# A change to a kernel

A Trainium2 kernel in Tile. Each change is traced through the code before it is run; then its result is given, and at the end why.

## The inputs

From the reference program:

~~~python
D_MODEL = 1024
BATCH = 1
SEQ = 1024
DEPTH = 1
N_META = 16
BLOCK = 128
HEAD_DIM = 64
ROPE_THETA = 10000.0
EPS = 1e-6
NEG_INF = -1e30
SA_HEADS = 8
SA_KV_HEADS = 1
TOPK_MAX = 256
IDX_HEADS = 4
IDX_DIM = 64
SW_HEADS = 8
SW_KV_HEADS = 2
WINDOW = 128
D_FF = 2816
IN_SIZES = (
    SA_HEADS * HEAD_DIM,
    SA_KV_HEADS * HEAD_DIM,
    SA_KV_HEADS * HEAD_DIM,
    IDX_HEADS * IDX_DIM,
    IDX_DIM,
    IDX_HEADS,
    SW_HEADS * HEAD_DIM,
    SW_KV_HEADS * HEAD_DIM,
    SW_KV_HEADS * HEAD_DIM,
    D_MODEL,
    D_MODEL,
)
IN_WIDTH = int(sum(IN_SIZES))
IN_SPLITS = tuple(int(v) for v in np.cumsum(IN_SIZES)[:-1])
kernel_name = "hybrid_dsa_swa_sink_macaron_meta"
_drawn_inputs = setup_inputs
def setup_inputs(seed: int = 0) -> dict:
    key = jax.random.key(seed)
    ks = jax.random.split(key, 20)
    f32 = jnp.float32
    nrm = lambda k, shape, fan_in: jax.random.normal(k, shape, f32) * (fan_in ** -0.5)
    gain = lambda k, shape: 1.0 + 0.01 * jax.random.normal(k, shape, f32)
    L = DEPTH
    return {
        "x": jax.random.normal(ks[0], (BATCH, SEQ, D_MODEL), f32),
        "meta_tokens": jax.random.normal(ks[1], (N_META, D_MODEL), f32),
        "norm_ffn1": gain(ks[2], (L, D_MODEL)),
        "w_ffn1_gate": nrm(ks[3], (L, D_MODEL, D_FF), D_MODEL),
        "w_ffn1_up": nrm(ks[4], (L, D_MODEL, D_FF), D_MODEL),
        "w_ffn1_down": nrm(ks[5], (L, D_FF, D_MODEL), D_FF),
        "norm_mix": gain(ks[6], (L, D_MODEL)),
        "w_in": nrm(ks[7], (L, D_MODEL, IN_WIDTH), D_MODEL),
        "sinks": 0.5 * jax.random.normal(ks[8], (L, SW_HEADS), f32),
        "w_branch_sparse": nrm(ks[9], (L, SA_HEADS * HEAD_DIM, D_MODEL), SA_HEADS * HEAD_DIM),
        "w_branch_swa": nrm(ks[10], (L, SW_HEADS * HEAD_DIM, D_MODEL), SW_HEADS * HEAD_DIM),
        "w_out": nrm(ks[11], (L, D_MODEL, D_MODEL), D_MODEL),
        "norm_ffn2": gain(ks[12], (L, D_MODEL)),
        "w_ffn2_gate": nrm(ks[13], (L, D_MODEL, D_FF), D_MODEL),
        "w_ffn2_up": nrm(ks[14], (L, D_MODEL, D_FF), D_MODEL),
        "w_ffn2_down": nrm(ks[15], (L, D_FF, D_MODEL), D_FF),
        "norm_final": gain(ks[16], (D_MODEL,)),
    }
def setup_inputs(seed=0):
    import zlib
    import numpy as np
    out = dict(_drawn_inputs(seed))
    spreads = {}
    factors = {'norm_ffn1': 8.0, 'norm_mix': 8.0, 'sinks': 8.0, 'norm_ffn2': 8.0, 'norm_final': 5.712}
    for name, (base, spread) in spreads.items():
        noise = np.random.default_rng([zlib.crc32(name.encode()), seed]).standard_normal(out[name].shape)
        drawn = base * np.exp(spread * noise) if base else spread * noise
        out[name] = __import__('jax').numpy.asarray(drawn.astype(out[name].dtype))
    for name, factor in factors.items():
        out[name] = (out[name] * factor).astype(out[name].dtype)
    return out
~~~

## The kernel

This version passes the check below. Parts that the changes do not touch are left out, as marked.

~~~python
import heapq
import re
from contextlib import ExitStack
import numpy as np
import concourse.bass as bass
import concourse.tile as tile
from concourse import mybir
from concourse._compat import with_exitstack
F16 = mybir.dt.float16
F32 = mybir.dt.float32
I32 = mybir.dt.int32
U16 = mybir.dt.uint16
AF = mybir.ActivationFunctionType
ALU = mybir.AluOpType
P = 128
D = 1024
KD = D // P
SEQ = 1024
META = 16
T = META + SEQ
DFF = 2816
NF = DFF // P
NB = SEQ // P
HD = 64
TOPK = 256
ORDERED = {mybir.EngineType.PE, mybir.EngineType.DVE, mybir.EngineType.Activation, mybir.EngineType.Pool}
NEG = -1e30
MARK = -3e38
EPS = 1e-6
BYTES = {F16: 2, F32: 4, I32: 4, U16: 2}
WS = 256.0
HS = 0.25
HW = (528, 512)
HS0 = (0, 528, 1040)
SUB_ALL = (((0, 272), (272, 528)), ((0, 512),))
SUB_TOK = (((0, 512),), ((0, 512),))
F_GROUPS = ((0, 6), (6, 12), (12, 18), (18, 22))
class View:
    def __init__(self, base, ops, shape, dt):
        self.base, self.ops, self.shape, self.dt = base, ops, tuple(shape), dt
    def _with(self, op, shape, dt=None):
        return View(self.base, self.ops + (op,), shape, dt or self.dt)
    def __getitem__(self, idx):
        ops = self.ops or (("box", idx),)
        shape = np.broadcast_to(np.int8(0), self.shape)[idx].shape
        return View(self.base, ops + (lambda x: x[idx],), shape, self.dt)
    def rearrange(self, pattern, **sizes):
        def groups(text):
            return [(a or b).split() for a, b in re.findall(r"\(([^)]*)\)|(\S+)", text)]
        left, right = (groups(side) for side in pattern.split("->"))
        size = dict(sizes)
        for names, n in zip(left, self.shape):
            known = int(np.prod([size[a] for a in names if a in size] or [1]))
            for a in names:
                if a not in size:
                    size[a] = n // known
        shape = [int(np.prod([size[a] for a in names])) for names in right]
        return self._with(lambda x: x.rearrange(pattern, **sizes), shape)
    def bitcast(self, dt):
        n = self.shape[-1] * BYTES[self.dt] // BYTES[dt]
        return self._with(lambda x: x.bitcast(dt), self.shape[:-1] + (n,), dt)
    def to_broadcast(self, shape):
        return self._with(lambda x: x.to_broadcast(shape), shape)
# ... lines 64 to 78 left out
    def get(self):
        x = self.base.real()
        for op in self.ops:
            if not isinstance(op, tuple):
                x = op(x)
        return x
class Lazy(View):
    def __init__(self, shape, dt, make, key, bufs, whole):
        View.__init__(self, self, (), shape, dt)
        self.make, self.key, self.bufs, self.whole = make, key, bufs, whole
        self.made = None
        self.live = False
        self.seen = []
        self.first = None
        self.uses, self.till = [], 0.0
    def real(self):
        if self.made is None:
            self.made = self.make()
        return self.made
TABLES = {AF.Sqrt: 0, AF.Silu: 1, AF.Exp: 2, AF.Tanh: 2, AF.Sign: 2}
def overlap(a, b):
    return a is None or b is None or all(x0 < y1 and y0 < x1 for (x0, x1), (y0, y1) in zip(a, b))
class Engine:
    def __init__(self, plan, name, real):
        self.__dict__.update(plan=plan, name=name, real=real)
    def __getattr__(self, op):
        return lambda *a, **k: self.plan.add(self, op, a, k)
class Plan:
    def __init__(self, nc, tc):
        self.nc, self.tc, self.on = nc, tc, False
        for name, real in (("tensor", "PE"), ("vector", "DVE"), ("scalar", "ACT"), ("gpsimd", "POOL"), ("sync", "SP")):
            setattr(self, name, Engine(self, real, getattr(nc, name)))
        self.items, self.old = [], []
        self.shift = 0
    def tile(self, pool, shape, dt, tag, name, bufs, psum=False):
        t = Lazy(shape, dt, lambda: pool.tile(shape, dt, tag=tag, name=name, bufs=bufs), (id(pool), tag), bufs, psum)
        if not self.on:
            t.real()
        return t
# ... lines 118 to 157 left out
        busy, done = self.cost(engine.name, op, outs, ins)
        if engine.name == "ACT" and "accum_out" in kw:
            busy, done = busy + 0.1, done + 0.19
        deps, new = set(), []
# ... lines 162 to 183 left out
    def start(self):
        self.on = True
    def run(self, keep=(), margin=0.25, early=0.0):
# ... lines 187 to 191 left out
        ready = [0.0] * count
        dies = [[] for _ in range(count)]
        queues, free = {}, {}
        tiles = {}
# ... lines 196 to 221 left out
        def settle(i):
            e = items[i][0].name
            heapq.heappush(future[e], (ready[i], items[i][8], i))
        def grant(key):
            q, f = queues.get(key, ()), free[key]
            while q and f:
                i, b = q.pop()
                t = min(f)
                f.remove(t)
                ready[i] = max(ready[i], t)
                waits[i] -= 1
                if not waits[i]:
                    settle(i)
        for i in range(count):
            if not waits[i]:
                settle(i)
        for key in list(queues):
            grant(key)
        while len(order) < count:
# ... lines 241 to 266 left out
            if e == "SP":
                size = done - 2.2
                wire[0] = max(wire[0], t + 1.5) + size
                end = wire[0] + 1.2
            when[i] = t
            order.append(i)
            for j in users[i]:
                f = items[j][0].name
                lag = 0.04 if f == e else 0.07 + (margin if f == "PE" else 0.0)
                at = t if f == e == "PE" else end + lag
                ready[j] = max(ready[j], at)
                waits[j] -= 1
                if not waits[j]:
                    settle(j)
            for b in dies[i]:
                b.left, b.till = b.left - 1, max(b.till, end + 0.1)
                if b.key in free and not b.left:
                    free[b.key].append(b.till)
                    grant(b.key)
        self.on = False
        self.log = [(when[i], items[i]) for i in order]
        give = lambda x: x.get() if isinstance(x, View) else x
# ... lines 289 to 292 left out
        for b in tiles.values():
            b.seen, b.first, b.uses, b.till = [], None, [], 0.0
        self.items, self.old = [], []
        return max(clock.values())
def blocks_of(subs):
    out = []
    for c0, c1 in subs:
        if (c1 - c0) % P:
            out.append((c0, c0 + META))
            c0 += META
        while c0 < c1:
            out.append((c0, c0 + P))
            c0 += P
    return out
@with_exitstack
def layer_kernel(ctx: ExitStack, tc: tile.TileContext, xT, gains, wgu1, wd1, win, wvi, wbs, wbw, wout,
                 wgu2, wd2, sinks, rope, m_swa0, m_swa, m_sp0, eye, out):
    nc = Plan(tc.nc, tc)
    cst = ctx.enter_context(tc.tile_pool(name="cst", bufs=1))
    big = ctx.enter_context(tc.tile_pool(name="big", bufs=1))
    dram = ctx.enter_context(tc.tile_pool(name="dram", bufs=1, space=bass.MemoryType.DRAM))
    ph = {}
    def new(pool, shape, dt, tag=None, name=None, bufs=1):
        return nc.tile(pool, shape, dt, tag or name, name, bufs, pool is ph.get("ps"))
    def open_phase(name):
        ph["stack"] = ExitStack()
        ph["sb"] = ph["stack"].enter_context(tc.tile_pool(name="sb" + name, bufs=1))
        ph["ps"] = ph["stack"].enter_context(
            tc.tile_pool(name="ps" + name, bufs=1, space=bass.MemoryType.PSUM))
        ph["mix"] = name == "mix"
    def close_phase():
        ph["stack"].close()
    def hp(shape, dt, name):
        return new(big, shape, dt, tag="hp", name=name, bufs=36)
    def ntmp(name):
        return new(big, [P, 528], F32, tag="nt", name=name, bufs=2)
    def tmp(shape, dt, name):
        return new(big, shape, dt, tag="late", name=name, bufs=8)
    atmp = tmp
    def mcst(shape, dt, name, bufs=1):
        return new(ph["sb"], shape, dt, tag=name, name=name, bufs=bufs)
    def mmps(name):
        return new(ph["ps"], [P, 512], F32, tag="mm", name=name, bufs=3)
    def qkps(name):
        return new(ph["ps"], [P, 512], F32, tag="qk", name=name, bufs=2)
    def trps(name):
        if not ph["mix"]:
            return new(ph["ps"], [P, ph["S"], 512], F32, tag="w", name=name, bufs=8 // ph["S"])[:, 0, :]
        return new(ph["ps"], [P, 512], F32, tag="tr", name=name, bufs=2)
    def small(w, name):
        pool = cst if name.startswith("n_") else ph["sb"]
        return new(pool, [P, w], F32, tag=name, name=name, bufs=2)
    def ptile(name):
        return new(ph["sb"], [P, T], F32, tag="P", name=name, bufs=3)
    open_phase("ffn1")
    ph["S"] = 2
    nc.start()
    h = [[hp([P, HW[x]], F32, "h") for _ in range(KD)] for x in range(2)]
    CUT = 272
    for k in range(KD):
        nc.sync.dma_start(h[0][k][:, :CUT], xT[k][:, :CUT])
    g_all = new(cst, [P, 4, KD], F32, name="g_all")
    nc.sync.dma_start(g_all, gains)
    ident = new(cst, [P, P], F32, name="ident")
    nc.sync.dma_start(ident, eye)
    ones = new(cst, [P, 1], F32, name="ones")
    nc.vector.memset(ones, 1.0)
    def load_raw(src, n):
        st = new(big, [P, 1024], F32, tag="wst", name="wst", bufs=2)
        nc.sync.dma_start(st[:, :n], src)
        return st
    def split_w(sp, st, n):
        nc.scalar.activation(sp[:, 0, :n], st[:, :n], AF.Copy, scale=WS)
        nc.vector.scalar_tensor_tensor(sp[:, 1, :n], st[:, :n], WS, sp[:, 0, :n],
                                       op0=ALU.mult, op1=ALU.subtract)
    def wsp_tile():
        return new(big, [P, 2, 1024], F16, tag="wsp", name="wsp", bufs=4)
    def load_w(src, n, st=None):
        if st is None:
            st = load_raw(src, n)
        sp = wsp_tile()
        nc.shift = -300
        split_w(sp, st, n)
        nc.shift = 0
        return sp
    def mm3(ps, w, wcols, xt, xcols, start, stop):
        nc.tensor.matmul(ps, w[:, 0, wcols], xt[:, 0, xcols], start=start, stop=False)
        nc.tensor.matmul(ps, w[:, 0, wcols], xt[:, 1, xcols], start=False, stop=False)
        nc.tensor.matmul(ps, w[:, 1, wcols], xt[:, 0, xcols], start=False, stop=stop)
    def proj(ps, w, u, c0, c1):
        nk = len(u)
        for k in range(nk):
            mm3(ps, w, slice(k * P, (k + 1) * P), u[k], slice(c0, c1), k == 0, k == nk - 1)
    def square_into(k, hk, acc):
        w = hk.shape[1]
        if k == 0:
            nc.scalar.activation(acc[:, :w], hk, AF.Square)
        else:
            sq = ntmp("sq")
            nc.scalar.activation(sq[:, :w], hk, AF.Square)
            nc.vector.tensor_add(acc[:, :w], acc[:, :w], sq[:, :w])
    def new_acc():
        return new(big, [P, 528], F32, tag="acc", name="acc", bufs=2)
    def norm_stats(acc, subs):
        bl = blocks_of(subs)
        nb = len(bl)
        ps = trps("nsum")
        for j, (b0, _) in enumerate(bl):
            nc.tensor.matmul(ps[:, j:j + 1], acc[:, b0:b0 + P], ones, start=True, stop=True)
        a = small(8, "n_a")
        nc.vector.tensor_scalar(a[:, :nb], ps[:, :nb], 1.0 / D, EPS, op0=ALU.mult, op1=ALU.add)
        r = small(8, "n_r")
        nc.scalar.activation(r[:, :nb], a[:, :nb], AF.Sqrt)
        nc.vector.reciprocal(r[:, :nb], r[:, :nb])
        e = small(8, "n_e")
        newton(r[:, :nb], e[:, :nb], a[:, :nb])
        return r
    def newton(r, e, a):
        nc.vector.scalar_tensor_tensor(e, r, -0.5, r, op0=ALU.mult, op1=ALU.mult)
        nc.vector.tensor_mul(e, e, a)
        nc.vector.scalar_tensor_tensor(r, e, 1.5, r, op0=ALU.add, op1=ALU.mult)
    def norm_bcast(r, subs):
        bl = blocks_of(subs)
        res = []
        for s0, s1 in subs:
            ps = trps("nbc")
            for j, (b0, b1) in enumerate(bl):
                if s0 <= b0 < s1:
                    nc.tensor.matmul(ps[:, b0 - s0:b1 - s0], r[:, j:j + 1].to_broadcast([P, P]),
                                     ident[:, :b1 - b0], start=True, stop=True)
            res.append((s0, s1, ps))
        return res
    def fpage(shape, dt, name):
        return new(ph["sb"], shape, dt, tag="fp", name=name, bufs=19)
    def ftmp(name):
        return new(ph["sb"], [P, 528], F32, tag="ft", name=name, bufs=6)
    def fbtmp(name):
        return new(ph["sb"], [P, 528], F32, tag="fb", name=name, bufs=5)
    def wide(name):
        return new(ph["ps"], [P, ph["S"], 512], F32, tag="w", name=name, bufs=8 // ph["S"])
    def norm_u(r, hs, gi, subs, keep=False, saved=None):
        width = hs[0].shape[1]
        u = [hp([P, 2, width], F16, "u") for _ in range(KD)]
        rb = hp([P, width], F32, "rb") if keep else None
        for s0, s1, ps in norm_bcast(r, subs):
            w = s1 - s0
            for k in (range(KD) if saved is None else (0, 4, 1, 5, 2, 6, 3, 7)):
                if saved is not None and k % 4 < 2:
                    t = saved[k] = ftmp("un")
                else:
                    t = ntmp("un")
                nc.vector.scalar_tensor_tensor(t[:, :w], hs[k][:, s0:s1], g_all[:, gi, k:k + 1], ps[:, :w],
                                               op0=ALU.mult, op1=ALU.mult)
                nc.scalar.activation(u[k][:, 0, s0:s1], t[:, :w], AF.Copy)
                nc.vector.tensor_sub(u[k][:, 1, s0:s1], t[:, :w], u[k][:, 0, s0:s1])
            if keep:
                nc.scalar.activation(rb[:, s0:s1], ps[:, :w], AF.Copy)
        return (u, rb) if keep else u
    def ffn(u, rb, hs, gi, wgu, wd, other_half, passes, saved, before_passes):
        S = ph["S"]
# ... lines 453 to 455 left out
        vb = lambda t: t[:, :512].rearrange("p (s w) -> p s w", s=S)
        def split_x(dst, src):
            nc.scalar.activation(dst[:, 0, :], src, AF.Copy)
            nc.vector.tensor_sub(dst[:, 1, :], src, dst[:, 0, :])
        def new_hid(x):
            made[0] += 1
            shape = [P, 2, hs[x][0].shape[1]]
            if made[0] <= 8:
                return tmp(shape, F16, "hid")
            if made[0] <= 11:
                return fpage(shape, F16, "hid")
            if made[0] <= 19:
                return hp(shape, F16, "hid")
            return new(big, shape, F16, tag="nt", name="hid", bufs=2)
        made = [0]
        def halves_of(x):
            if x == 0:
                return [(s, s * wa, (s + 1) * wa) for s in range(S)]
            return [(0, 0, 512)]
        def plain(ps, w, tiles, x):
            for s, c0, c1 in halves_of(x):
                proj(ps[:, s, :c1 - c0], w, tiles, c0, c1)
        def pview(ps, x):
            return ps[:, :, :wa] if x == 0 else ps[:, 0:1, :512]
        def tview(t, x):
            return va(t) if x == 0 else t[:, None, :512]
# ... lines 482 to 503 left out
        def combine(a1, b1, a2, b2, t1):
            nc.gpsimd.tensor_sub(vb(t1), vb(b1), va(a1)[:, :, :wb])
            nc.gpsimd.tensor_sub(vb(b1), vb(b2), vb(b1))
            nc.gpsimd.tensor_sub(va(a1)[:, :, :wb], vb(b2), vb(t1))
            nc.gpsimd.tensor_sub(va(a2), va(a2), va(a1))
            return t1, a1, b1, a2
        WT = (512, S * wa, 512, S * wa)
        def make_t():
            res = [[], [], [], []]
            def gained(t, x, k):
                n = hs[x][k].shape[1]
                nc.vector.scalar_tensor_tensor(t[:, :n], hs[x][k], g_all[:, gi, k:k + 1], rb[x],
                                               op0=ALU.mult, op1=ALU.mult)
                return t
# ... lines 518 to 531 left out
        def product(ps, w, off, tiles, stride, n, start, stop):
            nk = len(tiles)
            for k in range(nk):
                wc = slice(off + k * P, off + (k + 1) * P)
                for j, (a, y) in enumerate(((0, 0), (0, 1), (1, 0))):
                    for s in range(S):
                        nc.tensor.matmul(ps[:, s, :n], w[:, a, wc], tiles[k][:, y, s * stride:s * stride + n],
                                         start=start and k == 0 and j == 0, stop=stop and k == nk - 1 and j == 2,
                                         skip_group_check=True)
        def sums(s1, s2, s3, s4, a11, a12, a21, a22):
            nc.vector.tensor_add(s1, a21, a22)
            nc.vector.tensor_sub(s2, s1, a11)
            nc.vector.tensor_sub(s3, a11, a21)
            nc.vector.tensor_sub(s4, a12, s2)
        def parts_of(x1, x2, x3, x4, n):
            return (x1, 0), (x1, n), (x2, 0), (x2, n), (x3, 0), (x3, n), (x4, 0)
        def high(sp, st, n):
            nc.scalar.activation(sp[:, 0, :n], st[:, :n], AF.Copy, scale=WS)
        def low(sp, st, n):
            nc.vector.scalar_tensor_tensor(sp[:, 1, :n], st[:, :n], WS, sp[:, 0, :n],
                                           op0=ALU.mult, op1=ALU.subtract)
        def sum_tiles():
            return [new(ph["sb"], [P, 1024], F32, tag="wS", name=n_, bufs=2) for n_ in ("sa", "sb")]
        def late_tiles():
            return (new(ph["sb"], [P, 2, 1024], F16, tag="ws", name="x3", bufs=2),
                    new(ph["sb"], [P, 2, 512], F16, tag="w4", name="x4", bufs=2))
        def wide_weights(src1, src2):
            r1 = load_raw(src1, 1024)
            r2 = load_raw(src2, 1024)
            x1 = wsp_tile()
            split_w(x1, r1, 1024)
            sa, sb = sum_tiles()
            lo, hi = slice(0, 512), slice(512, 1024)
            sums(sb[:, lo], sa[:, lo], sa[:, hi], sb[:, hi], r1[:, lo], r1[:, hi], r2[:, lo], r2[:, hi])
            x2 = wsp_tile()
            split_w(x2, sa, 1024)
            x3, x4 = late_tiles()
# ... lines 569 to 573 left out
        ND = (NF - F0) * P
        def pair_src(j):
            return wd[j][:, 2 * F0 * P:2 * F0 * P + 2 * ND]
        def fetch(i):
            if i == len(jobs):
                fetched[i] = [load_raw(pair_src(d), 2 * ND) for d in range(2)]
            elif i < len(jobs):
                n = 2 * jobs[i][3]
                fetched[i] = [load_raw(src, n) for src in jobs[i][1:3]]
        def prepare(i):
            if i == len(jobs):
                ready_w.extend(wsp_tile() for _ in range(2))
                return [(0, lambda op=op, x=x, r=r: op(x, r, 2 * ND)) for x, r in zip(ready_w, fetched.pop(i))
                        for op in (high, low)]
            n = jobs[i][3]
            lo, hi, both = slice(0, n), slice(n, 2 * n), 2 * n
            r1, r2 = fetched.pop(i)
            x1, x2 = wsp_tile(), wsp_tile()
            sa, sb = sum_tiles()
            x3, x4 = late_tiles()
            weights[i] = parts_of(x1, x2, x3, x4, n)
            one, two = n / 750, n / 420
            v = nc.vector
            return [
                (0, lambda: high(x1, r1, both)),
                (one, lambda: v.tensor_add(sb[:, lo], r2[:, lo], r2[:, hi])),
                (0, lambda: high(x4, r2[:, hi], n)),
                (one, lambda: v.tensor_sub(sa[:, lo], sb[:, lo], r1[:, lo])),
                (one, lambda: v.tensor_sub(sa[:, hi], r1[:, lo], r2[:, lo])),
                (0, lambda: high(x2, sa, both)),
                (one, lambda: v.tensor_sub(sb[:, hi], r1[:, hi], sa[:, lo])),
                (two, lambda: low(x1, r1, both)),
                (one, lambda: low(x4, r2[:, hi], n)),
                (0, lambda: fetch(i + 1)),
                (0, lambda: high(x3, sb, both)),
                (two, lambda: low(x2, sa, both)),
                (two, lambda: low(x3, sb, both)),
            ]
        todo, tail = [], []
        def pump(t):
            while todo and t > 0:
                cost, step = todo.pop(0)
                step()
                t -= cost
        def drain():
            pump(1e9)
        def fast(weights, blocks, order):
            a11, a12, s2, s3, s1, s4, a22 = weights
            b11, b21, b22, t1, t2, t3, t4 = blocks
            what = {"p1": ("pa", a11, b11, wa, wa, True), "p6": ("pb", s2, t2, wa, wa, True),
                    "p7": ("pc", s3, t3, wb, wb, True), "p5": ("pd", s1, t1, wb, wb, True),
                    "c11": ("pa", a12, b21, wa, wa, False), "p74": ("pc", a22, t4, wa, wa, False),
                    "p53": ("pd", s4, b22, wb, wb, False), "p3": ("pb", s4, b22, wb, wb, True)}
            banks = {}
            share = sum(c for c, _ in todo) / len(order)
            for name in order:
                bank, w, tiles, stride, n, start = what[name]
                if bank not in banks:
                    banks[bank] = wide(bank)
                ps = banks[bank]
                product(ps, *w, tiles, stride, n, start, True)
                pump(share)
                yield name, ps[:, :, :n]
            drain()
        UP = ("p1", "p6", "p7", "p5", "c11", "p74", "p53")
        DOWN = ("p1", "p7", "p5", "p6", "c11", "p74", "p53")
        turn = [0]
        def ranked(step):
            def go():
                was, nc.shift = nc.shift, -300
                step()
                nc.shift = was
            return go
        def joint(blocks, order):
            i = turn[0]
            turn[0] += 1
            own = [(c, ranked(step)) for c, step in prepare(i + 1)]
            todo.extend(own[:7] + tail[:4] + own[7:10] + tail[4:] + own[10:])
            tail.clear()
            return fast(weights.pop(i), blocks, order)
        def half_products(m, blocks, first, done):
            make = fbtmp if m else ftmp
            for what, ps in joint(blocks, UP):
                if what == "p1":
                    base = fbtmp("base")
                    nc.scalar.activation(va(base), ps, AF.Copy)
                elif what == "p6":
                    nc.vector.tensor_add(va(base), ps, va(base))
                elif what == "c11":
                    first(ps)
                elif what == "p7":
                    c22 = make("c22")
                    nc.vector.tensor_add(vb(c22), ps, va(base)[:, :, :wb])
                elif what == "p5":
                    nc.vector.tensor_add(vb(c22), ps, vb(c22))
                    done(3, c22, vb(c22))
                elif what == "p74":
                    c21 = make("c21")
                    nc.vector.tensor_add(va(c21), ps, va(base))
                    done(2, c21, va(c21))
                else:
                    c12 = va(base)[:, :, :wb]
                    nc.vector.tensor_add(c12, ps, c12)
                    done(1, base, c12)
        def urgent(steps):
            for step in steps:
                nc.shift = -200
                yield step
                nc.shift = 0
        def first_products(m, blocks, first, done):
            for what, ps in urgent(joint(blocks, FIRST)):
                if what == "p1":
                    base = fbtmp("base")
                    nc.scalar.activation(va(base), ps, AF.Copy)
                elif what == "p3":
                    c12 = ftmp("c12")
                    nc.scalar.activation(vb(c12), ps, AF.Copy)
                elif what == "c11":
                    first(ps)
                elif what == "p7":
                    c22 = ftmp("c22")
# ... lines 695 to 698 left out
                elif what == "p6":
                    nc.vector.tensor_add(vb(c22), ps[:, :, :wb], vb(c22))
                    done(3, c22, vb(c22))
                    nc.vector.tensor_add(va(base), ps, va(base))
                    nc.vector.tensor_add(vb(c12), va(base)[:, :, :wb], vb(c12))
                    done(1, c12, vb(c12))
                else:
                    c21 = ftmp("c21")
                    nc.vector.tensor_add(va(c21), ps, va(base))
                    done(2, c21, va(c21))
        def gate_part(blocks):
            gates = [None] * 4
            def first(ps):
                t = ftmp("g11")
                nc.scalar.activation(va(t), ps, AF.Silu, scale=1.0 / WS)
                gates[0] = (t, va(t))
            def done(i, t, v):
                if i == 1:
                    c = ftmp("g12")
                    nc.scalar.activation(vb(c), v, AF.Silu, scale=1.0 / WS)
                    gates[1] = (c, vb(c))
                else:
                    nc.scalar.activation(v, v, AF.Silu, scale=1.0 / WS)
                    gates[i] = (t, v)
            half_products(0, blocks, first, done)
            return gates
        def up_part(blocks, gates):
            def done(i, v):
                g = gates[i][1]
                nc.vector.scalar_tensor_tensor(g, v, HS / WS, g, op0=ALU.mult, op1=ALU.mult)
            half_products(1, blocks, lambda ps: done(0, ps), lambda i, t, v: done(i, v))
            return [g[0] for g in gates]
        def add_down(d, x, ps, w, src=None):
            hv = va(hs[0][d])[:, :, :w] if x == 0 else vb(hs[1][d])
            nc.vector.scalar_tensor_tensor(hv, ps, DS, hv, op0=ALU.mult, op1=ALU.add)
        DS = 0.5 / (HS * WS)
        def fast_down(d, blocks):
            for what, ps in joint(blocks, DOWN):
                if what == "p1":
                    base = fbtmp("base")
                    nc.scalar.activation(va(base), ps, AF.Copy, scale=DS)
                elif what == "p6":
                    nc.vector.scalar_tensor_tensor(va(base), ps, DS, va(base), op0=ALU.mult, op1=ALU.add)
# ... lines 742 to 751 left out
        for f0, f1 in F_GROUPS:
            for f in range(f0, f1, 2):
                if f:
                    jobs.append(("u", wgu[2 * f + 1], wgu[2 * f + 3], 512))
                if f == f1 - 2 and f1 < NF or f0 < f < f1 - 2 or f == f0 < f1 - 2:
                    jobs.append(("g", wgu[2 * f + 4], wgu[2 * f + 6], 512))
            n = (f1 - f0) // 2 * P
# ... lines 759 to 762 left out
        def split_later(lst, t, x, when=None):
            dst = new_hid(x)
            lst.append(dst)
            n = dst.shape[2]
            when = todo if when is None else when
            when.append((0, lambda: nc.scalar.activation(dst[:, 0, :], t[:, :n], AF.Copy)))
            when.append((0.7, lambda: nc.vector.tensor_sub(dst[:, 1, :], t[:, :n], dst[:, 0, :])))
# ... lines 770 to 778 left out
            def squares(s):
                x, c0, c1 = sl[s]
                for k in range(KD):
                    t = (acc[x][:, c0:c1] if k == 0 else (ntmp if k % 2 else fbtmp)("sq")[:, :width[s]])
                    nc.scalar.activation(t, hs[x][k][:, c0:c1], AF.Square)
                    if k:
                        nc.vector.tensor_add(acc[x][:, c0:c1], acc[x][:, c0:c1], t)
            def nblocks(s):
                x, c0, c1 = sl[s]
                return blocks_of(((c0, c1),))
# ... lines 789 to 804 left out
            def norm_part(s, k):
                x, c0, c1 = sl[s]
                if x and len(un[1]) <= k:
                    raise IndexError(k)
                t = un[x][k][:, c0:c1]
                nc.vector.scalar_tensor_tensor(t, hs[x][k][:, c0:c1], g_all[:, gi, k:k + 1], rb[s],
                                               op0=ALU.mult, op1=ALU.mult)
                nc.scalar.activation(u[x][k][:, 0, c0:c1], t, AF.Copy)
                nc.vector.tensor_sub(u[x][k][:, 1, c0:c1], t, u[x][k][:, 0, c0:c1])
            def weight(i):
                split_w(sp[i], raws[i], 1024)
# ... lines 816 to 877 left out
        def first_gate(blocks):
            gates = [None] * 4
            def first(ps):
                t = ftmp("g11")
                nc.scalar.activation(va(t), ps, AF.Silu, scale=1.0 / WS)
                gates[0] = (t, va(t))
            def done(i, t, v):
                nc.scalar.activation(v, v, AF.Silu, scale=1.0 / WS)
                gates[i] = (t, v)
            first_products(0, blocks, first, done)
            return gates
        FIRST = ("p1", "p3", "c11", "p7", "p5", "p6", "p74")
# ... lines 890 to 930 left out
        ready = None
        for x, subs, done in passes:
# ... lines 933 to 935 left out
            for d in range(KD):
# ... lines 937 to 939 left out
                if ph["mix"]:
# ... lines 941 to 949 left out
                    if ready and d == 0:
                        r = norm_stats(*ready[:2])
                    if ready and d == 1:
                        ready[2](r)
                    continue
                ps = wide("pdn")
# ... lines 956 to 963 left out
                if d == 0:
                    warm = small(1, "n_warm")
                    nc.scalar.activation(warm, acc[:, c0:c0 + 1], AF.Sqrt)
                if ready and d == 0:
                    r = norm_stats(*ready[:2])
                if ready and d == 1:
                    ready[2](r)
            ready = acc, subs, done
        return acc
    raws = [load_raw(wgu1[0], 1024)]
    for k in range(KD):
        nc.sync.dma_start(h[0][k][:, CUT:], xT[k][:, CUT:HS0[1]])
    raws.append(load_raw(wgu1[1], 1024))
    for i in (2, 3):
        raws.append(new(ph["sb"], [P, 1024], F32, tag="wS", name="wst", bufs=2))
        nc.sync.dma_start(raws[i], wgu1[i])
    for k in range(KD):
        nc.sync.dma_start(h[1][k], xT[k][:, HS0[1]:])
    u2 = []
    hsp = new(dram, [KD, P, T], F32, name="hspill")
    def mix_norm(x, r):
        u2.append(norm_u(r, h[x], 1, SUB_ALL[x]))
        for k in range(KD):
            nc.sync.dma_start(hsp[k][:, HS0[x]:HS0[x + 1]], h[x][k])
    def to_mix():
        close_phase()
        open_phase("mix")
        nc.start()
    acc = ffn(None, None, h, 0, wgu1, wd1, None,
              ((0, SUB_ALL[0], lambda r: mix_norm(0, r)), (1, SUB_ALL[1], None)), None, to_mix)
    cos, sin = [], []
    for lst, i in ((cos, 0), (sin, 1)):
        for x in range(2):
            t = hp([P, HW[x]], F32, "cs")
            nc.sync.dma_start(t, rope[i][:, HS0[x]:HS0[x + 1]])
            lst.append(t)
    msk0 = mcst([P, META + P], F32, "msk0")
    nc.sync.dma_start(msk0, m_swa0)
    msk1 = mcst([P, 2 * P], F32, "msk1")
    nc.sync.dma_start(msk1, m_swa)
    sp0 = mcst([P, META + P], F32, "sp0")
    nc.sync.dma_start(sp0, m_sp0)
    snk = mcst([P, 8], F32, "snk")
    nc.sync.dma_start(snk, sinks.to_broadcast([P, 8]))
    snk8 = mcst([P, 8], F32, "snk8")
    nc.vector.tensor_scalar(snk8, snk, 8.0, None, op0=ALU.mult)
    def rope_split(w1, w2, x, subs):
        ys = [tmp([P, 2, 528], F16, "ry") for _ in range(2)]
        o = subs[0][0]
        for c0, c1 in subs:
            w = c1 - c0
            p1 = mmps("rp1")
            proj(p1[:, :w], w1, u2[x], c0, c1)
            p2 = mmps("rp2")
            proj(p2[:, :w], w2, u2[x], c0, c1)
            for y, a, b, op in ((ys[0], p1, p2, ALU.subtract), (ys[1], p2, p1, ALU.add)):
                t1 = tmp([P, 528], F32, "rt1")
                t2 = tmp([P, 528], F32, "rt2")
                nc.vector.tensor_mul(t1[:, :w], a[:, :w], cos[x][:, c0:c1])
                nc.vector.tensor_mul(t2[:, :w], b[:, :w], sin[x][:, c0:c1])
                nc.gpsimd.tensor_tensor(out=t1[:, :w], in0=t1[:, :w], in1=t2[:, :w], op=op)
                nc.scalar.activation(y[:, 0, c0 - o:c1 - o], t1[:, :w], AF.Copy)
                nc.gpsimd.tensor_sub(y[:, 1, c0 - o:c1 - o], t1[:, :w], y[:, 0, c0 - o:c1 - o])
        return ys
    def stack_q(ys, qt):
        scr = new(dram, [2, 2, P, 512], F16, tag="qscr", name="qscr", bufs=3)
        for half in range(2):
            nc.sync.dma_start(scr[:, half].rearrange("l r t -> r l t"), ys[half][:, :, :512])
        rows = scr.rearrange("l h (p j) t -> (l h p) j t", j=4)
        for i in range(2):
            nc.sync.dma_start(qt[i], rows[:, 2 * i:2 * i + 2, :])
    def stack_k(ys, kts, w):
        scr = new(dram, [2, P, 2, w], F16, tag=f"kscr{w}", name="kscr")
        for half in range(2):
            nc.sync.dma_start(scr[half], ys[half][:, :, :w])
        rows = scr.rearrange("h (p j) l t -> (h p) j l t", j=4)
        for j in range(4):
            for dup in range(2):
                nc.sync.dma_start(kts[j][64 * dup:64 * dup + 64, :, :w], rows[:, j])
    def q_half(w1, w2, x):
        qt = [hp([P, 2, 512], F16, "q") for _ in range(2)]
        c0 = META if x == 0 else 0
        stack_q(rope_split(w1, w2, x, ((c0, c0 + 512),)), qt)
        return qt
    kt = [[hp([P, 2, HW[x]], F16, "k") for _ in range(4)] for x in range(2)]
    qi, qs, qa = [], [], []
    VW = 196
    vt = mcst([P, 2, NB + 1, 192], F16, "vt")
    wi = mcst([P, NB, 4], F32, "wi")
    wn = mcst([P, NB, 4], F32, "wn")
    def k_half(x):
        w1, w2 = load_w(win[0], 1024), load_w(win[1], 1024)
        stack_k(rope_split(w1, w2, x, SUB_ALL[x]), kt[x], HW[x])
    def q_groups(xs, first, n):
        res = [[] for _ in xs]
        for g in range(n):
            w1 = load_w(win[first + 2 * g], 1024)
            w2 = load_w(win[first + 2 * g + 1], 1024)
            for lst, x in zip(res, xs):
                lst.append(q_half(w1, w2, x))
        return res
    def v_half(x):
        wv = [load_w(wvi[:, :5 * VW], 5 * VW), load_w(wvi[:, 5 * VW:], 3 * VW)]
        for j in (range(5) if x == 0 else range(5, NB + 1)):
            c0 = 0 if j == 0 else META + P * (j - 1) - HS0[x]
            m = META if j == 0 else P
            ps = qkps("pv_t")
            n = 0
            for k in range(KD):
                w, kk = (wv[0], k) if k < 5 else (wv[1], k - 5)
                for a, b in ((0, 0), (1, 0), (0, 1)):
                    nc.tensor.matmul(ps[:m, :VW], u2[x][k][:, a, c0:c0 + m], w[:, b, kk * VW:(kk + 1) * VW],
                                     start=n == 0, stop=n == 3 * KD - 1)
                    n += 1
            nc.scalar.activation(vt[:m, 0, j, :], ps[:m, :192], AF.Copy, scale=1.0 / WS)
            nc.vector.scalar_tensor_tensor(vt[:m, 1, j, :], ps[:m, :192], 1.0 / WS, vt[:m, 0, j, :],
                                           op0=ALU.mult, op1=ALU.subtract)
            if j:
                nc.vector.tensor_scalar(wi[:, j - 1, :], ps[:, 192:196], 1.0 / (16 * WS), None, op0=ALU.mult)
                if by_drop(j - 1):
                    nc.vector.tensor_scalar(wn[:, j - 1, :], ps[:, 192:196], -1.0 / (16 * WS), None,
                                            op0=ALU.mult)
    def by_drop(b):
        return P * (b + 1) + META - TOPK < TOPK
    def v_meta(col_of):
        vm = mcst([P, 2, 512], F16, "vm")
        nc.gpsimd.memset(vm, 0.0)
        for hh in range(8):
            o = col_of(hh)
            nc.sync.dma_start(vm[16 * hh:16 * hh + 16, :, 64 * hh:64 * hh + 64], vt[0:16, :, 0, o:o + 64])
        return vm
    def pieces(w):
        n = -(-w // 512)
        step = -(-w // (n * 16)) * 16
        return [(c, min(w, c + step)) for c in range(0, w, step)]
    def qk(ps, qs, hh, b, head, c0, c1):
        lhs = qs[b // 4][hh // 4][(hh % 4) // 2][:, hh % 2, (b % 4) * P:(b % 4 + 1) * P]
        for x in range(2):
            s0, s1 = max(c0, HS0[x]), min(c1, HS0[x + 1])
            if s0 < s1:
                for hl in range(2):
                    nc.tensor.matmul(ps[:, s0 - c0:s1 - c0], lhs, kt[x][head][:, hl, s0 - HS0[x]:s1 - HS0[x]],
                                     start=hl == 0, stop=hl == 1)
    KA, KI, KS = 0, 1, 2
    sc = {}
    def score(b):
        w = META + P * (b + 1)
        raw = new(ph["sb"], [P, w], F32, tag=f"sc{b}", name=f"sc{b}")
        view = raw[:, ::-1] if by_drop(b) else raw
        wq = wn if by_drop(b) else wi
        for c0, c1 in pieces(w):
# ... lines 1115 to 1125 left out
        nc.vector.tensor_tensor(out=view[:, w - P:], in0=view[:, w - P:], in1=sp0[:, META:],
                                op=ALU.subtract if by_drop(b) else ALU.add)
        sc[b] = (raw, view)
    def by_max(b):
        w = META + P * (b + 1)
        raw, view = sc[b]
        drop = by_drop(b)
        for r in range((w - TOPK if drop else TOPK) // 8):
            m8 = small(8, f"m8_{b}")
            nc.vector.max(m8, raw)
            nc.vector.match_replace(out=raw, in_to_replace=m8, in_values=raw, imm_value=MARK)
        nc.vector.tensor_scalar(raw, raw, -2e38, NEG, op0=ALU.is_lt if drop else ALU.is_gt, op1=ALU.mult)
        if w - TOPK < P:
            nc.vector.tensor_add(view[:, w - P:], view[:, w - P:], sp0[:, META:])
    def search(bs):
        n = len(bs)
        nm = f"s{bs[0]}"
        def st(name, dt=I32, bufs=1):
            return mcst([P, n], dt, nm + name, bufs)
# ... lines 1145 to 1147 left out
        def accept(bias):
            s = st("S", F32, 2)
            for j, b in enumerate(bs):
                w = META + P * (b + 1)
                junk = new(ph["sb"], [P, T], F16, tag="jk", name="jk", bufs=1)
                nc.scalar.activation(junk[:, :w], sc[b][0], AF.Sign, bias=bias[:, j:j + 1],
                                     accum_out=s[:, j:j + 1])
            d = st("d", bufs=2)
            nc.vector.tensor_tensor(out=d, in0=s, in1=thr, op=ALU.is_ge)
            return d
# ... lines 1158 to 1190 left out
        raw = sc[b][0]
# ... lines 1192 to 1197 left out
        nc.vector.tensor_scalar(eq, raw, kth, None, op0=ALU.is_equal)
        nc.vector.tensor_tensor_scan(eq, eq, eq, 0.0, op0=ALU.add, op1=ALU.bypass)
        nc.vector.tensor_scalar(eq, eq, room, None, op0=ALU.is_le)
        nc.vector.scalar_tensor_tensor(eq, raw, kth, eq, op0=ALU.is_equal, op1=ALU.mult)
        nc.vector.tensor_add(eq, eq, gt)
        nc.vector.tensor_scalar(raw, eq, -1.0, -NEG, op0=ALU.add, op1=ALU.mult)
    def transposed(srcs, pt, base):
        for i in range(0, len(srcs), 4):
            part = srcs[i:i + 4]
            n = len(part) * P
            ps = trps("ptr")
            for j, s in enumerate(part):
                nc.tensor.transpose(ps[:, j * P:(j + 1) * P], s, ident)
            o = (base + i) * P
            nc.scalar.activation(pt[:, 0, o:o + n], ps[:, :n], AF.Copy)
            nc.vector.tensor_sub(pt[:, 1, o:o + n], ps[:, :n], pt[:, 0, o:o + n])
    def mm_pv(ps, pt, po, v, start, stop=False):
        for n, (a, c) in enumerate(((0, 0), (1, 0), (0, 1))):
            nc.tensor.matmul(ps, pt[:, a, po:po + P], v[c], start=start and n == 0, stop=stop and n == 2,
                             skip_group_check=True)
    def finish(pv, rec, oT, b):
        o = atmp([P, 8, HD], F32, "o")
        nc.vector.tensor_mul(o, pv.rearrange("p (h d) -> p h d", h=8), rec[:, :, None].to_broadcast([P, 8, HD]))
        of = o.rearrange("p h d -> p (h d)")
        ps = trps("otr")
        for c in range(4):
            nc.tensor.transpose(ps[:, c * P:(c + 1) * P], of[:, c * P:(c + 1) * P], ident)
        q0 = (b % 4) * P
        psv = ps.rearrange("p (c q) -> p c q", c=4)
        nc.scalar.activation(oT[:, 0, :, q0:q0 + P], psv, AF.Copy)
        nc.vector.tensor_sub(oT[:, 1, :, q0:q0 + P], psv, oT[:, 0, :, q0:q0 + P])
    def pttile(name):
        return new(ph["sb"], [P, 2, 1024], F16, tag="PT", name=name, bufs=2)
# ... lines 1231 to 1260 left out
        first = True
# ... lines 1262 to 1281 left out
    def meta_pv(pv, pm, vm):
        pmt = mcst([P, 2, P], F16, "pmt")
        transposed([pm.rearrange("p h m -> p (h m)")], pmt, 0)
        mm_pv(pv, pmt, 0, (vm[:, 0, :], vm[:, 1, :]), False, stop=True)
# ... lines 1286 to 1317 left out
    def new_oT():
        return new(ph["sb"], [P, 2, 4, 512], F16, tag="oT", name="oT", bufs=3)
    def gated(x, gw, bw, oT):
        pg = mmps("p_gate")
        c0 = META if x == 0 else 0
        proj(pg, gw, u2[x], c0, c0 + 512)
        gt = tmp([P, 528], F32, "gt")
        nc.scalar.activation(gt[:, :512], pg, AF.Tanh, scale=0.5 / WS)
        pb = mmps("p_br")
        for c in range(4):
            for n, (a, y) in enumerate(((0, 0), (0, 1), (1, 0))):
                nc.tensor.matmul(pb, bw[:, a, c * P:(c + 1) * P], oT[:, y, c, :],
                                 start=c == 0 and n == 0, stop=c == 3 and n == 2)
        return gt, pb
# ... lines 1332 to 1338 left out
        def scores(bs):
            for b in bs:
                if b:
                    score(b)
        first = 4 * x
# ... lines 1344 to 1359 left out
    def swa_merge(d):
        gw, bw = load_w(win[12 + d], 1024), load_w(wbw[d], 512)
        for x in range(2):
            mg = (hp if d < 7 else tmp)([P, 512], F32, "mg")
            gt, pb = gated(x, gw, bw, oT_w[x])
            nc.vector.scalar_tensor_tensor(mg, gt[:, :512], 1.0, pb, op0=ALU.add, op1=ALU.mult)
            merged[x].append(mg)
    def sparse_merge(x, d, lst):
        gw, bw = load_w(win[20 + d], 1024), load_w(wbs[d], 512)
        gt, pb = gated(x, gw, bw, oT_s[x])
        nc.vector.scalar_tensor_tensor(gt[:, :512], gt[:, :512], 1.0, pb, op0=ALU.add, op1=ALU.mult)
        nc.vector.tensor_add(gt[:, :512], gt[:, :512], merged[x][d])
        mt = hp([P, 2, 512], F16, "mt")
        nc.scalar.activation(mt[:, 0, :], gt[:, :512], AF.Copy, scale=0.5 / WS)
        nc.vector.scalar_tensor_tensor(mt[:, 1, :], gt[:, :512], 0.5 / WS, mt[:, 0, :],
                                       op0=ALU.mult, op1=ALU.subtract)
        lst.append(mt)
    def project_out(x, d0, d1, mT, acc):
        c0 = META if x == 0 else HS0[1]
        for d in range(d0, d1):
            w = load_w(wout[d], 1024)
            t = tmp([P, 528], F32, "hin")
            nc.sync.dma_start(t[:, :512], hsp[d][:, c0:c0 + 512])
            ps = mmps("p_out")
            proj(ps, w, mT, 0, 512)
            hd = hp([P, 512], F32, "h2")
            nc.vector.scalar_tensor_tensor(hd, ps, 1.0 / WS, t[:, :512], op0=ALU.mult, op1=ALU.add)
            h2[x].append(hd)
            square_into(d, hd, acc)
    def ffn2_norm(x, acc):
        u, rb = norm_u(norm_stats(acc, SUB_TOK[x]), h2[x], 2, SUB_TOK[x], keep=True, saved=saved2 if x else None)
        u3.append(u)
        rb3.append(rb)
    h2, u3, rb3, saved2 = [[]], [], [], {}
    mT0 = []
    acc = new_acc()
# ... lines 1396 to 1427 left out
    mT1, pre = [], []
# ... lines 1429 to 1433 left out
    acc = new_acc()
# ... lines 1435 to 1441 left out
    def write_out(x, c0, c1, r):
        (s0, s1, ps), = norm_bcast(r, ((c0, c1),))
        w = c1 - c0
        for k in range(KD):
            t = ftmp("yo")
            nc.vector.scalar_tensor_tensor(t[:, :w], h2[x][k][:, c0:c1], g_all[:, 3, k:k + 1], ps[:, :w],
                                           op0=ALU.mult, op1=ALU.mult)
            nc.sync.dma_start(out[k * P:(k + 1) * P, 512 * x + c0:512 * x + c1], t[:, :w])
    def last_pass(x, c0, c1):
        return x, ((c0, c1),), lambda r: write_out(x, c0, c1, r)
    passes = [last_pass(0, 0, 512), last_pass(1, 0, 512)]
    acc = ffn(u3, rb3, h2, 2, wgu2, wd2, lambda: ffn2_norm(1, acc), passes, saved2, nc.start)
    x, subs, done = passes[-1]
# ... lines 1455 to 1459 left out
    def chunks(w):
        kin, n = w.shape
        return np.ascontiguousarray(w.reshape(kin // P, P, n // P, P).transpose(2, 1, 0, 3)).reshape(
            n // P, P, kin)
# ... lines 1464 to 1467 left out
    def gu(n):
        s = np.stack([chunks(a[f"w_ffn{n}_gate"][0]), chunks(a[f"w_ffn{n}_up"][0])], axis=1)
        return np.ascontiguousarray(s.reshape(2 * NF, P, D))
    def down(n):
        c = chunks(a[f"w_ffn{n}_down"][0])
        c = c.reshape(KD // 2, 2, P, NF, P)
        parts = []
        for f0, f1 in F_GROUPS[:-1]:
            ev, od = c[:, :, :, f0:f1:2], c[:, :, :, f0 + 1:f1:2]
            parts += [ev[:, 0], od[:, 0], ev[:, 1], od[:, 1]]
        parts += [c[:, 0, :, F_GROUPS[-1][0]:], c[:, 1, :, F_GROUPS[-1][0]:]]
        return np.ascontiguousarray(np.concatenate(parts, axis=2)).reshape(KD // 2, P, 2 * DFF)
# ... lines 1480 to 1484 left out
    def halves(heads):
        return [np.stack([x[:, 32 * i:32 * i + 32] for x in heads], axis=2).reshape(D, P) for i in range(2)]
    def heads(x, lo, hi):
        return [x[:, HD * i:HD * (i + 1)] for i in range(lo, hi)]
# ... lines 1489 to 1513 left out
_ORDER = ["xT", "gains", "wgu1", "wd1", "win", "wvi", "wbs", "wbw", "wout", "wgu2", "wd2", "sinks", "rope",
          "m_swa0", "m_swa", "m_sp0", "eye"]
def kernel(**inputs):
# ... lines 1517 to 1521 left out
    for name in _ORDER:
        arr = np.ascontiguousarray(r[name])
        arrays[f"in_{name}_dram"] = arr
        args.append(nc.dram_tensor(f"in_{name}_dram", arr.shape, mybir.dt.from_np(arr.dtype),
                                   kind="ExternalInput").ap())
    args.append(nc.dram_tensor("out_0_dram", (D, SEQ), F32, kind="ExternalOutput").ap())
# ... lines 1528 to 1533 left out
~~~

## The check

Each version is built for the chip and then run in the instruction-level simulator with its race detector on. The run must end, and the outputs must be finite and agree with the reference within bounds. A version can fail by a data race, a semaphore race, a deadlock, NaN or inf, wrong values, a read of memory that it has not written, or a refusal by the build. The simulator fills memory that was never written with NaN and refuses most reads of bytes that still belong to an earlier tile. Tile gives a tile its slot at its first write; tiles of one tag take their slots in the order in which the code first writes them, while other ready work may be reordered; a deadlock over slots is found when the kernel is built. The race detector takes semaphore waits and drains, with what follows from them, as order. Queue order serves between TensorE's matmuls and transposes, except in the row-tile case below; on another engine it does not order a compute instruction's write after an earlier compute instruction's read, whatever the distance. It also counts as data races, when nothing orders them, two engines on one PSUM bank and 32-partition quadrant, reads included; two matmuls from different row tiles of one tiling mode into one bank and quadrant; and two Pool instructions in which different Q7 cores both read or both write the same 16 partitions, the cores being counted from each operand's start partition. A wait on an engine's compute instruction covers its earlier compute instructions. Most reads of SBUF or PSUM bytes last written under another tensor's name are refused, padding included.

## Change 1, to the kernel above

~~~diff
--- before.py
+++ after.py
@@ -367,6 +367,33 @@
                                        op0=ALU.mult, op1=ALU.subtract)
     def wsp_tile():
         return new(big, [P, 2, 1024], F16, tag="wsp", name="wsp", bufs=4)
+    ready = {}
+    def load_ready(m):
+        sp = wsp_tile()
+        nc.sync.dma_start(sp, ready[m])
+        return sp
+    def chores():
+        def fetch(c):
+            raw = hp([P, 528], F32, "raw")
+            return raw, (0, lambda: nc.sync.dma_start(raw[:, :512], win[c // 2][:, c % 2 * 512:c % 2 * 512 + 512]))
+        def split(c, raw):
+            sp = hp([P, 2, 528], F16, "pre")
+            if c % 2 == 0:
+                ready[c // 2] = new(dram, [P, 2, 1024], F16, name=f"wready{c // 2}")
+            dst = ready[c // 2][:, :, c % 2 * 512:c % 2 * 512 + 512]
+            return [(0, lambda: nc.scalar.activation(sp[:, 0, :512], raw[:, :512], AF.Copy, scale=WS)),
+                    (0.7, lambda: nc.vector.scalar_tensor_tensor(sp[:, 1, :512], raw[:, :512], WS, sp[:, 0, :512],
+                                                                 op0=ALU.mult, op1=ALU.subtract)),
+                    (0, lambda: nc.sync.dma_start(dst, sp[:, :, :512]))]
+        raw, step = fetch(0)
+        yield [step]
+        for c in range(24):
+            done = split(c, raw)
+            if c < 23:
+                raw, step = fetch(c + 1)
+                done.append(step)
+            yield done
+    chore = chores()
     def load_w(src, n, st=None):
         if st is None:
             st = load_raw(src, n)
@@ -649,6 +676,8 @@
             turn[0] += 1
             own = [(c, ranked(step)) for c, step in prepare(i + 1)]
             todo.extend(own[:7] + tail[:4] + own[7:10] + tail[4:] + own[10:])
+            if gi == 0 and not nc.on and i % 1 == 0:
+                todo.extend(next(chore, []))
             tail.clear()
             return fast(weights.pop(i), blocks, order)
         def half_products(m, blocks, first, done):
@@ -1052,13 +1081,12 @@
     wi = mcst([P, NB, 4], F32, "wi")
     wn = mcst([P, NB, 4], F32, "wn")
     def k_half(x):
-        w1, w2 = load_w(win[0], 1024), load_w(win[1], 1024)
+        w1, w2 = load_ready(0), load_ready(1)
         stack_k(rope_split(w1, w2, x, SUB_ALL[x]), kt[x], HW[x])
     def q_groups(xs, first, n):
         res = [[] for _ in xs]
         for g in range(n):
-            w1 = load_w(win[first + 2 * g], 1024)
-            w2 = load_w(win[first + 2 * g + 1], 1024)
+            w1, w2 = load_ready(first + 2 * g), load_ready(first + 2 * g + 1)
             for lst, x in zip(res, xs):
                 lst.append(q_half(w1, w2, x))
         return res
~~~

### Trace

1. The diff, hunk by hunk.
 - After `wsp_tile`: a dict `ready`; `load_ready(m)` (tag "wsp", DMA from DRAM); generator `chores()` allocating `raw` [P,528] F32 and `pre` [P,2,528] F16 from tag "hp" (36 slots), plus 12 DRAM tiles `wready0..11`, [P,2,1024] F16.
 - In `joint`: when `gi == 0 and not nc.on`, one chore list is appended to `todo`.
 - `k_half`: two `load_w` calls become `load_ready(0)`, `load_ready(1)`.
 - `q_groups`: two `load_w` calls become `load_ready`.

2. Names. Is `ready` captured wrongly, given that `ffn` has `ready = None`? That assignment is local to `ffn`; `chores` is defined in `layer_kernel` and closes over the dict. `raw`, `sp` and `dst` are locals of one call of `fetch` or `split`, so the lambdas do not share a late-bound value. Names are sound.

3. Number of chores. The generator yields 1 + 24 = 25 lists. Printed jobs: f = 0, 2, …, 20 gives 10 "u" (all but f=0) and 10 "g" (all but f=20). `down` lays out four parts per group for the three groups of `F_GROUPS[:-1]`, over KD // 2 = 4 chunk pairs, which suggests 12 more. That is about 32 joints, of which those that run while `nc.on` add no chore. Where `run` is called inside `ffn` is left out (lines 890 to 930), so the exact count of joints with planning off is not shown; 25 seems reachable. `to_mix` closes the phase and calls `nc.start()`, so a `run` happened earlier.

4. Are the 12 entries those that get read? c = 0..23 makes `ready[0..11]`. K uses 0 and 1. Query chunks: 8 sparse, 4 index and 8 window heads, four heads per pair, are 5 pairs, indices 2 to 11. `swa_merge` starts at `win[12 + d]` with `load_w`. The range matches.

5. Legality and values. `raw[:, :512]` is 2048 of 2112 bytes; the ACT Copy with `scale=WS` and the DVE multiply-subtract are the same arithmetic as `split_w`, by columns 0..511 and 512..1023. The DMA of `sp[:, :, :512]` keeps dtype F16, so no cast is asked of the SP queue; the Trainium skill's DMA page ties casts to GpSimd. Shapes [128,2,512] agree on both sides. The store and the later `load_ready` read are on the same named DRAM tile, whose dependencies Tile follows. No wrong value and no unwritten read follows from these lines.

6. Space in bytes: "hp" slots are 528 × 4 = 2112 bytes and 2 × 528 × 2 = 2112 bytes. No SBUF growth; the tag's count of 36 is unchanged. The question is then who holds the 36 slots during ffn1.

7. Holders of "hp" in ffn1. `h = [[hp(...) for _ in range(KD)] for x in range(2)]`: 16, live to the end, since `add_down` updates them in place. `fast` takes seven blocks `b11, b21, b22, t1, t2, t3, t4`, and KD / 2 = 4 chunks each: 28 F16 tiles, read by every gate and up product of all groups. `new_hid` hands out 21 tiles: 8 "late", 3 `fpage`, 8 `hp` (made 12 to 19), 2 "nt"; 3 pairs per group × 7 blocks = 21 agrees. `fpage` has 19 slots, 3 for hid, leaving 16 for t1..t4 (4 × 4). The other 12 blocks, b11, b21, b22, then sit in "hp", as `u` does in `norm_u`. Total: 16 + 12 + 8 = 36. The allocation of these blocks (`make_t`, `first_pair`) is partly left out, so the 12 is inferred; the last two hids going to "nt" fits a full "hp".

8. Outstanding chore tiles. `yield [step]` writes raw(0). Each later list is ACT write of pre(c), DVE read of raw(c), DMA out, and, in all but the last, DMA write of raw(c+1). So after every list but the last, one raw remains held until the next joint's list writes pre. Does the series end before the hids fill? Joints ahead of the first down product: about the gate and up of f = 2 and 4 and the gate of f = 6; the series needs 25. From the first list on, one raw is therefore outstanding in group 0.

9. Running group 0. Its third set of hids (made 15 to 21) is queued by `split_later` into `todo` or a passed list after the up of f=4. The next `joint` appends `own`, `tail`, then the chore, so those in `todo` stand ahead of that joint's pre(c). At made 18: 28 + 7 hids + raw(c) = 36 held. Made 19 asks for a slot next. Nothing in "hp" is free.

10. Who could free one? The h tiles and u blocks are needed by later groups. The 7 hids are released only after the down products, which contract over all 21 hid tiles, made 19 included. raw(c) is released only after the DVE subtract, which reads `sp[:, 0, :512]`, written by the ACT step for pre(c). pre(c) is an "hp" tile whose first write comes later in code, so by tag order it waits behind made 19 (and needs a slot itself). Cycle: made 19 → raw(c) → pre(c) → made 19.

11. Does another order escape it? If a list lies before made 19, it ends with raw(c+1), and the same count, 28 + 7 + 1, stands with pre(c+1) behind. Made 19 does not fall between pre(c) and raw(c+1) either, since `todo.extend(next(chore, []))` adds those steps contiguously. Reordering other ready work does not help, since the tag's first writes keep code order. With one spare slot more, made 19 would get through, but then pre(c) would wait for hids released by the down products.

12. Remaining places. `load_ready` fills "wsp" (4 slots) as `load_w` did, one first write each, so no new hold there. The added ACT and DVE steps touch no PSUM, and Tile orders their reads and writes, so no race arises.

13. Weighing: the arithmetic, DRAM hand-over and operands hold. The tag "hp" is exactly full at 36 with the eight hid tiles, while the chores keep one more tile alive whose release sits behind them. The forecast is a slot deadlock found at build, with the left-out block allocation as the uncertainty.

Verdict before the run: it deadlocks (chance of passing: 27 in 100).

### Result

The version deadlocked.

~~~text
DeadlockException: Deadlock detected!
Tile wst_1814 (needed by I-1815, InstDMACopy from kernel.py::152) is waiting for a slot of tag 'wst' (without tag= or offset=, a tile's tag is its name) of pool 'big' (bufs=2); all of that tag's slots are held by wst_1578, wst_1580.
Tile hid_1674 (needed by I-1783, InstActivation from kernel.py::152) is waiting for a slot of tag 'hp' of pool 'big' (bufs=36); all of that tag's slots are held by h_134, h_136, h_140, h_143, h_146, h_150, h_154, h_156, h_75, h_77, h_79, h_81, h_83, h_85, h_87, h_89, hid_1219, hid_1220, hid_1221, hid_1669, hid_1670, hid_1671, hid_1673, raw_1463, u_187, u_191, u_194, u_227, u_232, u_266, u_279, u_316, u_565, u_577, u_611, u_624.
If the tiles on a line above must be live at the same time, raise bufs= for their tag or give some of them another tag.
  line 1556, in kernel: with tile.TileContext(nc) as tc:
~~~

## Trying a fix

Steps 7 to 10 of the trace found it: the 36 "hp" holders are 16 h, 12 u, seven hid and raw_1463, and hid_1674 is the eighth hid. A repair must keep raw and pre out of "hp"; likely idle then, the two 2112-byte "acc" slots suit, without raising bufs.

~~~diff
--- before.py
+++ after.py
@@ -375,8 +375,8 @@
     def chores():
         def fetch(c):
-            raw = hp([P, 528], F32, "raw")
+            raw = new(big, [P, 528], F32, tag="acc", name="raw", bufs=2)
             return raw, (0, lambda: nc.sync.dma_start(raw[:, :512], win[c // 2][:, c % 2 * 512:c % 2 * 512 + 512]))
         def split(c, raw):
-            sp = hp([P, 2, 528], F16, "pre")
+            sp = new(big, [P, 2, 528], F16, tag="acc", name="pre", bufs=2)
             if c % 2 == 0:
                 ready[c // 2] = new(dram, [P, 2, 1024], F16, name=f"wready{c // 2}")
~~~

Without chores, "hp" needs 36 of 36 slots. A chore needs raw(c) and pre(c), exactly two "acc" slots, and raw(c+1) follows once raw(c) is read. The norm's accumulators likely die at their sums without waiting for a chore, and all 25 lists likely end before the passes create new ones. SBUF does not grow. The open risks are a left-out use of "acc" and the unprinted number of joints with planning off. Chance of passing: 85 in 100.

The patched version passed the check.

The pass confirms that "hp" suffices once raw and pre leave it and that "acc" carries them in this build; it was not run on a chip. That "acc" was idle, and that all lists end before the passes, were guesses at left-out lines that the pass does not prove. The patch cures the fault and keeps the whole change. That a repair must keep raw and pre out of "hp" was too strict: the message also names raising `bufs=` for the tag, which was not run. The patch gives up overlap: raw(c+1) waits for the subtract, pre(c+1) for the store of pre(c).

## Why change 1 failed

Tiles of one tag are first written in code order, and a slot comes back only after its tile's last use. So a held tile must not depend, for its release, on a later first write in the same tag when that tag is full and none of its other tiles can be released first. This is the stated slot order of Tile. Before the change the eight hid tiles were the last that group 0 asked of "hp", and they just fitted. The wait of the "wst" tile is likely a consequence.

On a chip. The build stops while the instructions are being ordered, so no program exists and nothing reaches a chip.

The trace in hindsight. The forecast was right, and by the real cause; steps 7 to 10 decided it. Step 7's 12 block tiles were inferred from partly left-out lines (`make_t`, `first_pair`), and the message settles that count. Step 9's place of the hids ahead of the next chore also rested on left-out callers; the order of the tile ids fits it. Step 11's case of one spare slot was not run. Step 3's exact joint count stays open, but in the patched version the check found no unwritten read and no wrong value. The trace named no second fault.

To carry over. When new work takes tiles from a shared tag, count that tag's live tiles at its fullest moment, and check whether the new tile's release needs another tile of the same tag whose first write comes later in code order.
